# A change to a kernel

A Trainium2 kernel in Tile for eight cores. Each change is traced through the code before it is run; then its result is given, and at the end why.

## The inputs

From the reference program:

~~~python
D_MODEL = 1024
BATCH = 1
SEQ = 256
DEPTH = 1
MEM_LEN = 256
DA_HEADS = 4
DA_QK_DIM = 64
DA_V_DIM = 2 * DA_QK_DIM
DA_QK_WIDTH = DA_HEADS * 2 * DA_QK_DIM
DA_WIDTH = DA_HEADS * DA_V_DIM
Q_BLOCK = 128
HG_HEADS = 4
HG_K = 128
HG_V = 128
HG_WIDTH = HG_HEADS * HG_K
HG_CHUNK = 64
CA_HEADS = 4
CA_DIM = 128
CA_WIDTH = CA_HEADS * CA_DIM
N_BRANCH = 3
IN_WIDTHS = (DA_QK_WIDTH, DA_QK_WIDTH, DA_WIDTH,
             HG_WIDTH, HG_WIDTH, HG_HEADS * HG_V, HG_HEADS * HG_V,
             CA_WIDTH, N_BRANCH * D_MODEL)
IN_TOTAL = sum(IN_WIDTHS)
N_EXPERTS = 16
N_GROUPS = 4
EXPERTS_PER_GROUP = N_EXPERTS // N_GROUPS
TOP_K = 2
D_EXPERT = 512
EPS = 1e-6
kernel_name = "hybrid_diffattn_hgrn2_memxattn_groupmoe"
_drawn_inputs = setup_float32
def setup_float32(seed: int = 0) -> dict:
    key = jax.random.key(0)
    ks = jax.random.split(key, 20)
    f32 = jnp.float32
    D = D_MODEL
    n = lambda k, shape, s: jax.random.normal(k, shape, f32) * s
    return {
        "x": n(ks[0], (BATCH, SEQ, D), 1.0),
        "mem": n(ks[1], (BATCH, MEM_LEN, D), 1.0),
        "g_mix": 1.0 + n(ks[2], (DEPTH, D), 0.02),
        "w_in": n(ks[3], (DEPTH, D, IN_TOTAL), D ** -0.5),
        "da_lambda": n(ks[4], (DEPTH, 4, DA_QK_DIM), 0.1),
        "da_sub_g": 1.0 + n(ks[5], (DEPTH, DA_V_DIM), 0.02),
        "hg_lower_bounds": n(ks[6], (DEPTH, HG_WIDTH), 0.1),
        "hg_out_g": 1.0 + n(ks[7], (DEPTH, HG_V), 0.02),
        "g_mem": 1.0 + n(ks[8], (DEPTH, D), 0.02),
        "w_mem_kv": n(ks[9], (DEPTH, D, 2 * CA_WIDTH), D ** -0.5),
        "w_branch": n(ks[10], (DEPTH, N_BRANCH, DA_WIDTH, D), DA_WIDTH ** -0.5),
        "w_out": n(ks[11], (DEPTH, D, D), 0.5 * D ** -0.5),
        "g_ffn": 1.0 + n(ks[12], (DEPTH, D), 0.02),
        "w_router": n(ks[13], (D, N_EXPERTS), D ** -0.5),
        "router_bias": n(ks[14], (N_EXPERTS,), 0.01),
        "w_exp_gate": n(ks[15], (DEPTH, N_EXPERTS, D, D_EXPERT), D ** -0.5),
        "w_exp_up": n(ks[16], (DEPTH, N_EXPERTS, D, D_EXPERT), D ** -0.5),
        "w_exp_down": n(ks[17], (DEPTH, N_EXPERTS, D_EXPERT, D), 0.5 * D_EXPERT ** -0.5),
        "g_final": 1.0 + n(ks[18], (D,), 0.02),
    }
def setup_float32(seed=0):
    import zlib
    import numpy as np
    out = dict(_drawn_inputs(seed))
    spreads = {}
    factors = {'da_lambda': 58.724,
     'hg_out_g': 20.341,
     'g_mem': 8.0,
     'g_final': 8.447,
     'da_sub_g': 5.471,
     'g_ffn': 3.359}
    for name, (base, spread) in spreads.items():
        noise = np.random.default_rng([zlib.crc32(name.encode()), seed]).standard_normal(out[name].shape)
        drawn = base * np.exp(spread * noise) if base else spread * noise
        out[name] = __import__('jax').numpy.asarray(drawn.astype(out[name].dtype))
    for name, factor in factors.items():
        out[name] = (out[name] * factor).astype(out[name].dtype)
    return out
def setup_inputs():
    return {k: jnp.asarray(v).astype(jnp.bfloat16) for k, v in setup_float32(0).items()}
~~~

## The kernel

This version passes the check below.

~~~python
import numpy as np
from contextlib import ExitStack
from concourse import mybir
import concourse.bass as bass
from concourse.masks import make_identity
BF = mybir.dt.bfloat16
F32 = mybir.dt.float32
U32 = mybir.dt.uint32
ALU = mybir.AluOpType
ACT = mybir.ActivationFunctionType
AX = mybir.AxisListType
GROUPS = [list(range(8))]
EPS = 1e-6
NEG = -1e30
BIG = 1e30
ALL = ("core_a", "core_b", "hbm")
CAP = 64
OFF = 1024
def input_shard_spec():
    return {
        "w_branch": (None, None, None, ALL),
        "w_out": (None, ALL, None),
        "w_exp_gate": (None, ALL, None, None),
        "w_exp_up": (None, ALL, None, None),
        "w_exp_down": (None, ALL, None, None),
    }
SHARE = {"xsrc": "shl8", "w_d0": "hhl8", "w_d1": "shl8", "zs": "xt", "dS": "st", "hs": "st", "gt": "hho8", "ysel": "hE", "xs": "hK", "x2g": "hth", "h2T": "hkk", "aT": "hlf", "x3": "hvv", "PT": "hD", "mgH": "q0"}
def _tables():
    i = np.arange(128)
    s, t = i[:, None], i[None, :]
    cols = [np.eye(128), np.ones((128, 128))]
    for half in (64, 32, 16, 8):
        node = 2 * half
        cols.append((s // node == t // node) & (s % node < half) & (t % node >= half))
    cols.append((s // 8 == t // 8) & (s <= t))
    row = lambda p: p // 64 * 16 + p % 16
    cols.append(row(s) == row(t))
    cols.append(row(s) == np.arange(32)[None, :])
    cols.append(s < t)
    cols.append(t // 16 % 4 == s)
    cols.append(np.broadcast_to(np.arange(CAP)[None, :] - OFF, (128, CAP)))
    shared = np.concatenate([c.astype(np.float32) for c in cols], axis=1)
    percore = np.zeros((8, 128, 517), np.float32)
    for c in range(8):
        h, role = c // 2, c % 2
        if role == 0:
            slope = 2.0 ** (-8.0 * (h + 1) / 4)
            for j in range(2):
                q, k = j * 128 + i[:, None], np.arange(256)[None, :]
                percore[c, :, j * 256:(j + 1) * 256] = np.where(q >= k, -slope * (q - k), NEG)
            percore[c, 0:64, 513] = 0.125
            percore[c, 64:128, 514] = 0.125
        else:
            percore[c, :, 513] = 128 ** -0.5
        percore[c, :, 512] = role
        percore[c, :, 515] = 1 - role
        percore[c, :, 516] = 0.8 * (1 - role)
    return shared, percore
def kernel(tc, ins, outs):
    nc = tc.nc
    out = outs[0]
    shared_np, percore_np = _tables()
    NS = shared_np.shape[1]
    shared_d = nc.inline_tensor(shared_np, name="tab_shared")
    percore_d = nc.inline_tensor(percore_np, name="tab_core")
    pid = nc.partition_id()
    head = pid // 2
    role = pid % 2
    with ExitStack() as ctx:
        cp = ctx.enter_context(tc.sbuf_pool(name="const", bufs=1))
        wp = ctx.enter_context(tc.sbuf_pool(name="wts", bufs=1))
        ap = ctx.enter_context(tc.sbuf_pool(name="act", bufs=1))
        pt = ctx.enter_context(tc.psum_pool(name="pt", bufs=2))
        pm = ctx.enter_context(tc.psum_pool(name="pm", bufs=3))
        pa = ctx.enter_context(tc.psum_pool(name="pa", bufs=3))
        def sb(shape, dt, name):
            return ap.tile(shape, dt, name=name, tag=SHARE.get(name, name))
        ld = nc.sync.dma_start
        x = ins["x"][0]
        mem = ins["mem"][0]
        w_in = ins["w_in"][0].rearrange("(k p) n -> p k n", p=128)
        w_kv = ins["w_mem_kv"][0].rearrange("(k p) n -> p k n", p=128)
        xt = sb([128, 2, 1024], BF, "xt")
        ld(out=xt[:, 0], in_=x[0:128, :])
        gcol = cp.tile([128, 2, 8], BF, name="gcol")
        nc.scalar.dma_start(out=gcol[:, 0, :], in_=ins["g_mix"][0].rearrange("(k p) -> p k", p=128))
        ld(out=xt[:, 1], in_=x[128:256, :])
        cs = cp.tile([128, NS], F32, name="cs")
        def wload(dst, src, off):
            return ld(out=dst, in_=src[:, :, bass.ds(off, 128)])
        def wtile(src, off, name):
            t = wp.tile([128, 8, 128], BF, name=name)
            if src is not None:
                wload(t[:], src, off)
            return t
        w_hf = wtile(w_in, 2048 + head * 128, "w_hf")
        w_hi = wtile(w_in, 2560 + head * 128, "w_hi")
        ld(out=cs[:, 0:256], in_=shared_d[:, 0:256])
        w_hq = wtile(w_in, 1536 + head * 128, "w_hq")
        w_hg = wtile(w_in, 3072 + head * 128, "w_hg")
        w_q = wtile(w_in, head * 128 + role * 3584, "w_q")
        st = sb([128, 2, 1024], BF, "st")
        w_k = wtile(None, 0, "w_k")
        w_v = wtile(None, 0, "w_v")
        for arm in tc.Switch({mybir.EngineType.SP: role}, 2):
            ld(out=st[:], in_=(mem if arm else x).rearrange("(t p) d -> p t d", p=128))
            ld(out=gcol[:, 1, :], in_=ins["g_mem" if arm else "g_mix"][0].rearrange("(k p) -> p k", p=128))
            wload(w_k[:], w_kv if arm else w_in, (0 if arm else 512) + head * 128)
            wload(w_v[:], w_kv if arm else w_in, (512 if arm else 1024) + head * 128)
        pc = cp.tile([128, 517], F32, name="pc")
        ld(out=pc[:], in_=percore_d[bass.ds(pid, 1)].rearrange("o p f -> p (o f)"))
        ld(out=cs[:, 256:], in_=shared_d[:, 256:])
        lamt = cp.tile([128, 4, 64], BF, name="lamt")
        ld(out=lamt[:], in_=ins["da_lambda"][0:1].to_broadcast([128, 4, 64]))
        gd = cp.tile([128, 2], BF, name="gd")
        ld(out=gd[:, 0:1], in_=ins["da_sub_g"][0].rearrange("(p o) -> p o", o=1))
        ld(out=gd[:, 1:2], in_=ins["hg_out_g"][0].rearrange("(p o) -> p o", o=1))
        BR = (1, 0, 2)
        w_gt = [wtile(w_in, 4096 + b * 1024 + pid * 128, f"w_gt{b}") for b in BR]
        w_br = wp.tile([128, 12, 128], BF, name="w_br")
        ld(out=w_br[:], in_=ins["w_branch"][0].rearrange("b (h p) n -> p (b h) n", p=128))
        w_o = wp.tile([128, 1024], BF, name="w_o")
        ld(out=w_o[:], in_=ins["w_out"][0])
        g4 = cp.tile([4, 2, 256], BF, name="g4")
        for j, gv in enumerate((ins["g_ffn"][0], ins["g_final"][:])):
            ld(out=g4[:, j, :], in_=gv.rearrange("(q f) -> q f", q=4))
        w_rt = wp.tile([128, 8, 16], BF, name="w_rt")
        ld(out=w_rt[:], in_=ins["w_router"].rearrange("(k p) e -> p k e", p=128))
        rb = cp.tile([32, 16], BF, name="rb")
        ld(out=rb[:], in_=ins["router_bias"][:].unsqueeze(0).to_broadcast([32, 16]))
        w_g = wp.tile([128, 2, 8, 512], BF, name="w_g")
        w_u = wp.tile([128, 2, 8, 512], BF, name="w_u")
        w_d = []
        chunks = []
        def after(i, j):
            tc.add_manual_dep(i.ins, j.ins.name, mybir.DependencyInfo(mybir.DependencyClass.Sync, mybir.DependencyReason.DATA), reason="pace")
        def wchunk(dst, src, dep=None):
            i = ld(out=dst, in_=src)
            if len(chunks) >= 2:
                after(i, chunks[-2])
            if dep is not None:
                after(i, dep)
            chunks.append(i)
        wsrc = []
        for e in range(2):
            for (wt, nm) in ((w_g, "w_exp_gate"), (w_u, "w_exp_up")):
                v = ins[nm][0, e].rearrange("(k p) n -> p k n", p=128)
                for q in range(2):
                    wsrc.append((wt[:, e, q * 4:q * 4 + 4], v[:, q * 4:q * 4 + 4]))
        def load_next(n, dep=None):
            for _ in range(n):
                if len(chunks) < 8:
                    wchunk(*wsrc[len(chunks)], dep)
                else:
                    e, q = (len(chunks) - 8) // 2, len(chunks) % 2
                    v = ins["w_exp_down"][0, e].rearrange("(k p) n -> p k n", p=128)
                    if q == 0:
                        w_d.append(sb([128, 4, 1024], BF, f"w_d{e}"))
                    wchunk(w_d[e][:, q * 2:q * 2 + 2], v[:, q * 2:q * 2 + 2], dep)
        load_next(6)
        o = 0
        def take(n):
            nonlocal o
            o += n
            return cs[:, o - n:o]
        ident = take(128)
        ones = take(128)
        masks = take(512)
        dmask = take(128)
        bsum = take(128)
        bsum32 = take(32)
        ltri = take(128)
        qsel = take(128)
        iota = take(CAP)
        halfc = pc[:, 512:513]
        yall = [sb([128, 8, 2, 128], BF, n) for n in ("yallH", "yallA0", "yallA1")]
        xrcv = sb([128, 8, 256], F32, "xrcv")
        hall = sb([128, 8, 256], BF, "hall")
        call = sb([128, 2, 16], F32, "call")
        zr = sb([128, 8, 256], BF, "zr")
        oall = [sb([128, 4, 256], BF, f"oall{t}") for t in range(2)]
        shared = [t[:] for t in yall] + [xrcv[:], hall[:], call[:], zr[:]] + [t[:] for t in oall]
        cc = ctx.enter_context(tc.collective(replica_groups=GROUPS, shared_outs=shared, sems=10))
        sems = list(cc.sems)
        def bcast8(dst, src, **pat):
            rs = sems.pop(0)
            inc = cc.remote_dma_broadcast_einops(dst, src, remote_sem=rs, **pat)
            return lambda: cc.wait_inc(rs, inc, acquire=[dst])
        ctx.enter_context(tc.manual_schedule(engines={mybir.EngineType.PE, mybir.EngineType.DVE, mybir.EngineType.Activation, mybir.EngineType.Pool}))
        V, G, A, T = nc.vector, nc.gpsimd, nc.scalar, nc.tensor
        wz = cp.tile([128, 512], BF, name="wz")
        V.memset(wz[:], 0.0)
        identb = cp.tile([128, 128], BF, name="identb")
        make_identity(nc, identb[:])
        mhalf = cp.tile([128, 1], F32, name="mhalf")
        G.memset(mhalf[:], -0.5)
        AT = sb([128, 6, 128], F32, "hAT")
        G.memset(AT[:, 4], 0.0)
        def warm(n):
            psw = pt.tile([128, 512], F32, name="psw", tag="pt")
            for i in range(n):
                T.matmul(psw[:], lhsT=wz[:, 0:128], rhs=wz[:], start=True, stop=True)
        def rsq_ts(dst, ss, n, mul=1.0):
            V.tensor_scalar(out=dst, in0=ss, scalar1=mul / n, scalar2=mul * EPS, op0=ALU.mult, op1=ALU.add)
        def rsq_pow(dst):
            G.tensor_tensor(out=dst, in0=dst, in1=mhalf[0:dst.shape[0]].to_broadcast(list(dst.shape)), op=ALU.pow)
        def gscale(out_, in_, s):
            G.tensor_scalar(out=out_, in0=in_, scalar1=s, scalar2=0.0, op0=ALU.mult, op1=ALU.add)
        def square(src, ss, scale=1.0):
            junk = ap.tile([128, 1024], BF, name="junk", tag="junk", bufs=2)
            n = src.shape[1]
            A.activation(junk[:, 0:n], src, ACT.Square, accum_out=ss, scale=scale)
        class Split:
            def __init__(self, src, hi, lo, g, name):
                self.src, self.hi, self.lo, self.g, self.name = src, hi, lo, g, name
                self.ps, self.prod = {}, []
            def tr(self, j, c):
                self.ps[j, c] = (pa if c else pt).tile([128, 4, 128], BF, name="ps_t", tag="pa" if c else "pt")
                for k in range(c * 4, c * 4 + 4):
                    T.transpose(self.ps[j, c][:, k - c * 4], self.src[:, j, k * 128:(k + 1) * 128], identb[:])
            def mul(self, j, c):
                sl = slice(c * 4, c * 4 + 4)
                if c == 0:
                    self.prod.append(ap.tile([128, 8, 128], F32, name="prod_" + self.name, tag="prod", bufs=2))
                V.tensor_tensor(out=self.prod[j][:, sl], in0=self.ps[j, c][:], in1=self.g[:, sl].unsqueeze(2).to_broadcast([128, 4, 128]), op=ALU.mult)
            def high(self, j, c):
                sl = slice(c * 4, c * 4 + 4)
                A.copy(self.hi[:, sl, j], self.prod[j][:, sl])
            def low(self, j, c, eng):
                sl = slice(c * 4, c * 4 + 4)
                eng.tensor_tensor(out=self.lo[:, sl, j], in0=self.prod[j][:, sl], in1=self.hi[:, sl, j], op=ALU.subtract)
        def mmT(ps, w, a, q):
            for k in range(8):
                T.matmul(ps, lhsT=w[:, k], rhs=a[q][:, k], start=(k == 0 and q == 0), stop=(k == 7 and q == 1))
        def mmN(ps, w, a, j, q):
            for k in range(8):
                T.matmul(ps, lhsT=a[q][:, k] if j is None else a[q][:, k, j], rhs=w[:, k], start=(k == 0 and q == 0 and not j), stop=(k == 7 and q == 1 and j != 0))
        def bc_diag(r, name):
            dg = ap.tile([128, 2, 128], F32, name="dg_" + name, tag="dg", bufs=1)
            for j in range(2):
                gscale(dg[:, j], ident, r[:, j:j + 1])
            return dg
        def bc_mm(dg):
            ps = pt.tile([128, 2, 128], F32, name="ps_bc", tag="pt")
            T.matmul(ps[:], lhsT=ones, rhs=dg[:], start=True, stop=True)
            return ps
        hhl8 = sb([128, 2, 8, 2, 128], BF, "hhl8")
        hx = (hhl8[:, 0], hhl8[:, 1])
        shl8 = sb([128, 2, 8, 2, 128], BF, "shl8")
        hs_ = (shl8[:, 0], shl8[:, 1])
        hho8 = sb([128, 2, 8, 128], BF, "hho8")
        ho = (hho8[:, 0], hho8[:, 1])
        R = sb([128, 2, 128], F32, "R")
        Rf = R[:].rearrange("p a b -> p (a b)")
        Rs = sb([128, 2, 128], F32, "Rs")
        rcol = sb([128, 2], F32, "rcol")
        rs_ = sb([128, 2], F32, "rs_")
        ssx = sb([128, 2], F32, "ssx")
        sss = sb([128, 2], F32, "sss")
        X = Split(xt, hx[0], hx[1], gcol[:, 0], "x")
        Y = Split(st, hs_[0], hs_[1], gcol[:, 1], "s")
        warm(5)
        for j in range(2):
            square(xt[:, j], ssx[:, j:j + 1])
        for j in range(2):
            for c in range(2):
                X.tr(j, c)
                X.mul(j, c)
                X.high(j, c)
        rsq_ts(rcol[:], ssx[:], 1024)
        rsq_pow(rcol[:])
        dgx = bc_diag(rcol, "x")
        for j in range(2):
            for c in range(2):
                X.low(j, c, V)
        for q in range(2):
            V.tensor_copy(out=ho[q], in_=hx[q][:, :, bass.ds(role, 1), :].rearrange("p k o t -> p k (o t)"))
        psf = pm.tile([128, 256], F32, name="ps_f", tag="pm")
        psi = pm.tile([128, 2, 128], F32, name="ps_i", tag="pm")
        mmT(psf[:], w_hf, hx, 0)
        for j in range(2):
            mmN(psi[:, j], w_hi, hx, j, 0)
        mmT(psf[:], w_hf, hx, 1)
        psbx = bc_mm(dgx)
        A.copy(R[:], psbx[:])
        for j in range(2):
            mmN(psi[:, j], w_hi, hx, j, 1)
        Ro = sb([128, 128], F32, "Ro")
        ro = sb([128, 1], F32, "ro")
        z = sb([128, 256], F32, "hz")
        V.tensor_tensor(out=z[:], in0=psf[:], in1=Rf, op=ALU.mult)
        V.tensor_copy(out=Ro[:], in_=R[:, bass.ds(role, 1), :].rearrange("p o t -> p (o t)"))
        V.tensor_copy(out=ro[:], in_=rcol[:, bass.ds(role, 1)])
        th = sb([128, 256], F32, "hth")
        A.activation(th[:], z[:], ACT.Tanh, scale=0.5)
        kk = sb([128, 256], F32, "hkk")
        G.tensor_scalar(out=kk[:], in0=th[:], scalar1=-0.25, scalar2=0.25, op0=ALU.mult, op1=ALU.add)
        kko = sb([128, 128], F32, "hkko")
        G.tensor_copy(out=kko[:], in_=kk[:, bass.ds(role * 128, 128)])
        thc = sb([128, 256], F32, "hthc")
        V.tensor_scalar(out=thc[:], in0=th[:], scalar1=-0.99999988, scalar2=None, op0=ALU.max)
        vv = sb([128, 2, 128], F32, "hvv")
        for j in range(2):
            A.activation(vv[:, j], psi[:, j], ACT.Copy, scale=rcol[:, j:j + 1])
        vo = sb([128, 128], F32, "hvo")
        G.tensor_copy(out=vo[:], in_=vv[:, bass.ds(role, 1), :].rearrange("p o t -> p (o t)"))
        psq_ = pm.tile([128, 128], F32, name="ps_hq", tag="pm")
        for q in range(2):
            mmT(psq_[:], w_hq, ho, q)
        zq = sb([128, 128], F32, "hzq")
        V.tensor_tensor(out=zq[:], in0=psq_[:], in1=Ro[:], op=ALU.mult)
        eq = sb([128, 128], F32, "heq")
        A.activation(eq[:], zq[:], ACT.Tanh, scale=0.5)
        psg_ = pm.tile([128, 128], F32, name="ps_hg", tag="pm")
        for q in range(2):
            mmN(psg_[:], w_hg, ho, None, q)
        for j in range(2):
            for c in range(2):
                Y.tr(j, c)
        gz = sb([128, 128], F32, "hgz")
        V.tensor_scalar(out=gz[:], in0=psg_[:], scalar1=ro[:], scalar2=None, op0=ALU.mult)
        sg = sb([128, 128], F32, "hsg")
        A.activation(sg[:], gz[:], ACT.Tanh, scale=0.5)
        lf = sb([128, 256], F32, "hlf")
        A.activation(lf[:], thc[:], ACT.Ln, bias=0.5, scale=0.5)
        qq = sb([128, 128], F32, "hqq")
        V.scalar_tensor_tensor(out=qq[:], in0=eq[:], scalar=1.0, in1=zq[:], op0=ALU.add, op1=ALU.mult)
        V.scalar_tensor_tensor(out=sg[:], in0=sg[:], scalar=1.0, in1=gz[:], op0=ALU.add, op1=ALU.mult)
        for j in range(2):
            for c in range(2):
                Y.mul(j, c)
                Y.high(j, c)
        for j in range(2):
            square(st[:, j], sss[:, j:j + 1])
        psqa = pm.tile([128, 256], F32, name="ps_q", tag="pm")
        for q in range(2):
            mmT(psqa[:], w_q, hx, q)
        Y.low(0, 0, G)
        Y.low(0, 1, G)
        Y.low(1, 0, V)
        Y.low(1, 1, V)
        q0 = sb([128, 256], F32, "q0")
        V.tensor_tensor(out=q0[:], in0=psqa[:], in1=Rf, op=ALU.mult)
        qm = sb([128, 2, 256], F32, "qm")
        psk = pm.tile([128, 256], F32, name="ps_k", tag="pm")
        psv = pm.tile([128, 2, 128], F32, name="ps_v", tag="pm")
        mmT(psk[:], w_k, hs_, 0)
        for j in range(2):
            mmN(psv[:, j], w_v, hs_, j, 0)
        lfo = sb([128, 128], F32, "hlfo")
        V.tensor_copy(out=lfo[:], in_=lf[:, bass.ds(role * 128, 128)])
        bo = sb([128, 128], F32, "hbo")
        V.tensor_tensor_scan(out=bo[:], data0=lfo[:], data1=lfo[:], initial=0.0, op0=ALU.add, op1=ALU.bypass)
        b1 = sb([128, 128], F32, "hb1")
        V.tensor_tensor_scan(out=b1[:], data0=lf[:, 0:128], data1=lf[:, 0:128], initial=0.0, op0=ALU.add, op1=ALU.bypass)
        D = sb([128, 5, 128], F32, "hD")
        for l, hf in enumerate((64, 32, 16, 8, 4)):
            v = bo[:].rearrange("p (n w) -> p n w", w=max(2 * hf, 8))
            w = v.shape[2]
            (G if l in (0, 2) else V).tensor_tensor(
                out=D[:, l].rearrange("p (n w) -> p n w", w=w), in0=v,
                in1=v[:, :, hf - 1:hf].to_broadcast([128, 128 // w, w]), op=ALU.subtract)
        rsq_ts(rs_[:], sss[:], 1024)
        rsq_pow(rs_[:])
        dgs = bc_diag(rs_, "s")
        for m in range(2):
            gscale(qm[:, m], q0[:], pc[:, 513 + m:514 + m])
        mmT(psk[:], w_k, hs_, 1)
        psbs = bc_mm(dgs)
        for j in range(2):
            mmN(psv[:, j], w_v, hs_, j, 1)
        E = sb([128, 4, 128], F32, "hE")
        Q = sb([128, 6, 128], F32, "hQ")
        K = sb([128, 6, 128], F32, "hK")
        A.activation(D[:, 0:4], D[:, 0:4], ACT.Abs)
        A.copy(Rs[:], psbs[:])
        A.activation(E[:], D[:, 0:4], ACT.Exp, scale=-1.0)
        kT = sb([128, 256], F32, "kT")
        V.tensor_tensor(out=kT[:], in0=psk[:], in1=Rs[:].rearrange("p a b -> p (a b)"), op=ALU.mult)
        A.activation(K[:, 4], D[:, 4], ACT.Exp, scale=-1.0)
        A.activation(K[:, 5], b1[:], ACT.Exp, bias=b1[:, 127:128], scale=-1.0)
        A.activation(Q[:, 4], D[:, 4], ACT.Exp)
        A.activation(Q[:, 5], bo[:], ACT.Exp)
        G.tensor_tensor(out=K[:, 4], in0=K[:, 4], in1=kko[:], op=ALU.mult)
        G.tensor_tensor(out=K[:, 5], in0=K[:, 5], in1=kk[:, 0:128], op=ALU.mult)
        av = sb([128, 2, 128], F32, "av")
        for j in range(2):
            A.activation(av[:, j], psv[:, j], ACT.Copy, scale=rs_[:, j:j + 1])
        gt = sb([128, 3, 256], F32, "gt")
        gq = []
        for b in range(3):
            for q in range(2):
                for k in range(8):
                    gq.append((b, q, k))
        gps = {}
        def gates(n):
            for _ in range(min(n, len(gq))):
                b, q, k = gq.pop(0)
                if q == 0 and k == 0:
                    gps[b] = pm.tile([128, 256], F32, name="ps_gt", tag="pm")
                T.matmul(gps[b][:], lhsT=w_gt[b][:, k], rhs=hx[q][:, k], start=(k == 0 and q == 0), stop=(k == 7 and q == 1))
        def gate_out(b):
            V.tensor_tensor(out=gt[:, b], in0=gps[b][:], in1=Rf, op=ALU.mult)
            A.activation(gt[:, b], gt[:, b], ACT.Tanh, scale=0.5)
        gdf = cp.tile([128, 2], F32, name="gdf")
        G.tensor_scalar(out=gdf[:, 0:1], in0=gd[:, 0:1], scalar1=pc[:, 516:517], scalar2=halfc, op0=ALU.mult, op1=ALU.add)
        gscale(gdf[:, 1:2], gd[:, 1:2], 0.5)
        lp = cp.tile([128, 2, 64], F32, name="lp")
        G.tensor_tensor(out=lp[:], in0=lamt[:, 0:4:2, :], in1=lamt[:, 1:4:2, :], op=ALU.mult)
        lsum = cp.tile([128, 2], F32, name="lsum")
        V.tensor_reduce(out=lsum[:], in_=lp[:], axis=AX.X, op=ALU.add)
        lexp = cp.tile([128, 2], F32, name="lexp")
        A.activation(lexp[:], lsum[:], ACT.Exp)
        nlam = cp.tile([128, 1], F32, name="nlam")
        G.tensor_tensor(out=nlam[:], in0=lexp[:, 1:2], in1=lexp[:, 0:1], op=ALU.subtract)
        G.tensor_scalar(out=nlam[:], in0=nlam[:], scalar1=1.0, scalar2=-0.2, op0=ALU.mult, op1=ALU.add)
        gscale(nlam[:], nlam[:], pc[:, 515:516])
        S = sb([128, 2, 2, 256], F32, "dS")
        mx = sb([128, 2, 2], F32, "dmx")
        l2 = sb([128, 2, 2], F32, "dl2")
        psS = []
        for j in range(2):
            gates(4)
            psS.append(pa.tile([128, 2, 256], F32, name="psS", tag="pa"))
            for m in range(2):
                T.matmul(psS[j][:, m], lhsT=qm[:, m, j * 128:(j + 1) * 128], rhs=kT[:], start=True, stop=True)
        V.tensor_tensor(out=Q[:, 0:4], in0=E[:], in1=qq[:].unsqueeze(1).to_broadcast([128, 4, 128]), op=ALU.mult)
        V.tensor_tensor(out=K[:, 0:4], in0=E[:], in1=kko[:].unsqueeze(1).to_broadcast([128, 4, 128]), op=ALU.mult)
        for j in range(2):
            V.tensor_tensor(out=S[:, j], in0=psS[j][:], in1=pc[:, j * 256:(j + 1) * 256].unsqueeze(1).to_broadcast([128, 2, 256]), op=ALU.add)
            V.tensor_reduce(out=mx[:, j], in_=S[:, j], axis=AX.X, op=ALU.max, negate=True)
            for m in range(2):
                A.activation(S[:, j, m], S[:, j, m], ACT.Exp, bias=mx[:, j, m:m + 1], accum_out=l2[:, j, m:m + 1])
        gates(4)
        psA = pa.tile([128, 4, 128], F32, name="psA", tag="pa")
        for l in range(4):
            T.matmul(psA[:, l], lhsT=K[:, l], rhs=Q[:, l], start=True, stop=True)
        V.tensor_tensor(out=Q[:, 4], in0=Q[:, 4], in1=qq[:], op=ALU.mult)
        V.scalar_tensor_tensor(out=Q[:, 5], in0=Q[:, 5], scalar=halfc, in1=qq[:], op0=ALU.mult, op1=ALU.mult)
        gates(4)
        psB = pa.tile([128, 2, 128], F32, name="psB", tag="pa")
        for l in range(2):
            T.matmul(psB[:, l], lhsT=K[:, 4 + l], rhs=Q[:, 4 + l], start=True, stop=True)
        V.tensor_tensor(out=AT[:, 0:4], in0=psA[:], in1=masks.rearrange("p (a b) -> p a b", a=4), op=ALU.mult)
        V.copy_predicated(AT[:, 4], dmask.bitcast(U32), psB[:, 0])
        A.copy(AT[:, 5], psB[:, 1])
        gates(8)
        pso = pa.tile([128, 128], F32, name="pso", tag="pa")
        for l in range(6):
            T.matmul(pso[:], lhsT=AT[:, l], rhs=vv[:, 0] if l == 5 else vo[:], start=(l == 0), stop=(l == 5))
        li = sb([128, 2, 2], F32, "dli")
        V.reciprocal(li[:], l2[:])
        rat = sb([128, 2], F32, "drat")
        V.scalar_tensor_tensor(out=rat[:], in0=li[:, :, 1], scalar=nlam[:], in1=l2[:, :, 0], op0=ALU.mult, op1=ALU.mult)
        pvt = pa.tile([128, 2, 2, 128], F32, name="pvt", tag="pa")
        PT = sb([128, 2, 2, 128], F32, "PT")
        for j in range(2):
            V.scalar_tensor_tensor(out=S[:, j, 0], in0=S[:, j, 1], scalar=rat[:, j:j + 1], in1=S[:, j, 0], op0=ALU.mult, op1=ALU.add)
        ssh = sb([128, 1], F32, "ssh")
        square(pso[:], ssh[:])
        for j in range(2):
            for c in range(2):
                T.transpose(pvt[:, j, c], S[:, j, 0, c * 128:(c + 1) * 128], ident)
        rsq_ts(ssh[:], ssh[:], 128)
        rsq_pow(ssh[:])
        V.tensor_copy(out=PT[:, 0], in_=pvt[:, 0])
        A.copy(PT[:, 1], pvt[:, 1])
        gates(6)
        gate_out(0)
        yb = sb([128, 128], F32, "yb")
        V.scalar_tensor_tensor(out=yb[:], in0=pso[:], scalar=ssh[:], in1=sg[:], op0=ALU.mult, op1=ALU.mult)
        pvo = pa.tile([128, 2, 128], F32, name="pvo", tag="pa")
        for j in range(2):
            for c in range(2):
                T.matmul(pvo[:, j], lhsT=PT[:, j, c], rhs=av[:, c], start=(c == 0), stop=(c == 1))
        ysrc = sb([128, 3, 2, 128], BF, "ysrc")
        psth = pa.tile([128, 128], F32, name="psth", tag="pa")
        T.transpose(psth[:], yb[:], ident)
        A.activation(ysrc[:, 0, 0], psth[:], ACT.Copy, scale=gdf[:, 1:2])
        ssa = sb([128, 2], F32, "ssa")
        for j in range(2):
            square(pvo[:, j], ssa[:, j:j + 1], scale=li[:, j, 0:1])
        V.scalar_tensor_tensor(out=ysrc[:, 0, 1], in0=psth[:], scalar=gdf[:, 1:2], in1=ysrc[:, 0, 0], op0=ALU.mult, op1=ALU.subtract)
        got_h = bcast8(yall[0][:], ysrc[:, 0], repeat="R p h f -> S p R h f")
        rsq_ts(ssa[:], ssa[:], 128)
        rsq_pow(ssa[:])
        gates(10)
        gate_out(1)
        V.tensor_scalar(out=ssa[:], in0=ssa[:], scalar1=pc[:, 515:516], scalar2=halfc, op0=ALU.mult, op1=ALU.add)
        V.tensor_tensor(out=ssa[:], in0=ssa[:], in1=li[:, :, 0], op=ALU.mult)
        ya = sb([128, 2, 128], F32, "ya")
        A.activation(ya[:, 0], pvo[:, 0], ACT.Copy, scale=ssa[:, 0:1])
        V.tensor_scalar(out=ya[:, 1], in0=pvo[:, 1], scalar1=ssa[:, 1:2], scalar2=None, op0=ALU.mult)
        psta = pa.tile([128, 2, 128], F32, name="psta", tag="pa")
        for j in range(2):
            T.transpose(psta[:, j], ya[:, j], ident)
        A.activation(ysrc[:, 1:3, 0], psta[:], ACT.Copy, scale=gdf[:, 0:1])
        V.scalar_tensor_tensor(out=ysrc[:, 1:3, 1], in0=psta[:], scalar=gdf[:, 0:1], in1=ysrc[:, 1:3, 0], op0=ALU.mult, op1=ALU.subtract)
        got_a = [bcast8(yall[1 + j][:], ysrc[:, 1 + j], repeat="R p h f -> S p R h f") for j in range(2)]
        gates(48)
        gate_out(2)
        qselb = cp.tile([4, 128], BF, name="qselb")
        G.tensor_copy(out=qselb[:], in_=qsel[0:4])
        ident4 = cp.tile([128, 128], BF, name="ident4")
        gscale(ident4[:], ident, 0.25)
        w_rf = wp.tile([128, 8, 16], F32, name="w_rf")
        G.tensor_copy(out=w_rf[:], in_=w_rt[:])
        rbp = cp.tile([32, 16], F32, name="rbp")
        G.tensor_scalar(out=rbp[:], in0=rb[:], scalar1=1.0, scalar2=0.5, op0=ALU.mult, op1=ALU.add)
        m1 = sb([32, 8], F32, "m1")
        G.memset(m1[:], NEG)
        ltrib = cp.tile([128, 128], BF, name="ltrib")
        G.tensor_copy(out=ltrib[:], in_=ltri)
        onesb = cp.tile([128, 128], BF, name="onesb")
        G.tensor_copy(out=onesb[:], in_=ones)
        offb = cp.tile([128, 128], BF, name="offb")
        gscale(offb[:], ident, -float(OFF))
        psq = pt.tile([128, 512], F32, name="psq", tag="pt")
        T.matmul(psq[:], lhsT=qselb[:], rhs=g4[:].rearrange("q j f -> q (j f)"), start=True, stop=True)
        gPf = cp.tile([128, 2, 256], F32, name="gPf")
        A.copy(gPf[:].rearrange("p j f -> p (j f)"), psq[:])
        pso_ = []
        for t in range(2):
            for c in range(2):
                ps = (pa if t else pm).tile([128, 512], F32, name=f"ps_o{t}{c}", tag="pa" if t else "pm")
                T.matmul(ps[:], lhsT=ident4[:], rhs=xt[:, t, c * 512:(c + 1) * 512], start=True, stop=False)
                pso_.append(ps)
        got_h()
        psb = pt.tile([128, 2, 128], F32, name="ps_b", tag="pt")
        for h in range(4):
            for q in range(2):
                T.matmul(psb[:], lhsT=w_br[:, 4 + h], rhs=yall[0][:, 2 * h:2 * h + 2, q, :],
                         start=(h == 0 and q == 0), stop=(h == 3 and q == 1))
        mgH = sb([128, 256], F32, "mgH")
        V.scalar_tensor_tensor(out=mgH[:], in0=gt[:, 0], scalar=1.0, in1=psb[:].rearrange("p a b -> p (a b)"), op0=ALU.add, op1=ALU.mult)
        xsrc = sb([128, 2, 1024], F32, "xsrc")
        A2A = dict(rearrange="R (S a) (q f) -> S (q a) R f", sizes={"S": 8, "a": 16, "q": 4, "f": 256})
        psbs_ = []
        for t in range(2):
            got_a[t]()
            psbs_.append(pt.tile([128, 2, 128], F32, name="ps_b", tag="pt"))
            for b in range(2):
                for h in range(4):
                    for q in range(2):
                        bm = T.matmul(psbs_[t][:, b], lhsT=w_br[:, b * 8 + h], rhs=yall[1 + t][:, 2 * h + b, q, :],
                                      start=(h == 0 and q == 0), stop=(h == 3 and q == 1))
        load_next(1, bm)
        got_x = []
        for t in range(2):
            tsl = slice(t * 128, (t + 1) * 128)
            mg = sb([128, 3, 128], F32, f"mg{t}")
            V.scalar_tensor_tensor(out=mg[:, 0:2], in0=gt[:, 1:3, tsl], scalar=1.0, in1=psbs_[t][:], op0=ALU.add, op1=ALU.mult)
            V.tensor_tensor(out=mg[:, 2], in0=mg[:, 0], in1=mgH[:, tsl], op=ALU.add)
            V.tensor_tensor(out=mg[:, 2], in0=mg[:, 2], in1=mg[:, 1], op=ALU.add)
            mhl = sb([128, 2, 128], BF, f"mhl{t}")
            A.copy(mhl[:, 0], mg[:, 2])
            V.tensor_tensor(out=mhl[:, 1], in0=mg[:, 2], in1=mhl[:, 0], op=ALU.subtract)
            for q in range(2):
                for c in range(2):
                    T.matmul(pso_[t * 2 + c][:], lhsT=mhl[:, q], rhs=w_o[:, c * 512:(c + 1) * 512], start=False, stop=(q == 1))
            V.tensor_scalar(out=xsrc[:, t, 0:512], in0=pso_[t * 2][:], scalar1=0.5, scalar2=None, op0=ALU.mult)
            A.activation(xsrc[:, t, 512:1024], pso_[t * 2 + 1][:], ACT.Copy, scale=0.5)
            got_x.append(bcast8(xrcv[t * 64:(t + 1) * 64], xsrc[:, t], **A2A))
        warm(7)
        for g in got_x:
            g()
        xs = sb([128, 2, 256], F32, "xs")
        x2 = sb([128, 256], F32, "x2")
        psx = pm.tile([128, 256], F32, name="psx", tag="pm")
        for r in range(3):
            T.matmul(psx[:], lhsT=ident, rhs=xrcv[:, r], start=(r == 0), stop=(r == 2))
        load_next(2, V.tensor_tensor(out=xs[:], in0=xrcv[:, 3:5], in1=xrcv[:, 5:7], op=ALU.add))
        V.tensor_tensor(out=xs[:, 0], in0=xs[:, 0], in1=xrcv[:, 7], op=ALU.add)
        V.tensor_tensor(out=xs[:, 0], in0=xs[:, 0], in1=xs[:, 1], op=ALU.add)
        V.tensor_tensor(out=x2[:], in0=psx[:], in1=xs[:, 0], op=ALU.add)
        ss2 = sb([128, 1], F32, "ss2")
        square(x2[:], ss2[:])
        x2g = sb([128, 256], F32, "x2g")
        V.tensor_tensor(out=x2g[:], in0=x2[:], in1=gPf[:, 0], op=ALU.mult)
        pst = pa.tile([128, 2, 128], F32, name="ps_ht", tag="pa")
        for c in range(2):
            T.transpose(pst[:, c], x2g[:, c * 128:(c + 1) * 128], ident)
        psn = pt.tile([128, 2], F32, name="psn", tag="pt")
        T.matmul(psn[0:32, 1:2], lhsT=bsum32, rhs=ss2[:], start=True, stop=True)
        T.matmul(psn[:, 0:1], lhsT=bsum, rhs=ss2[:], start=True, stop=True)
        r32 = sb([32, 1], F32, "r32")
        h2T = sb([128, 2, 4, 32], F32, "h2T")
        perm = lambda c: (h2T[:, c].rearrange("p q (t a) -> p q t a", t=2), pst[:, c].rearrange("p (t q a) -> p q t a", t=2, q=4))
        A.copy(*perm(0))
        rsq_ts(r32[:], psn[0:32, 1:2], 1024, mul=4.0)
        rsq_pow(r32[:])
        A.copy(*perm(1))
        r2 = sb([128, 1], F32, "r2")
        rsq_ts(r2[:], psn[:, 0:1], 1024)
        rsq_pow(r2[:])
        psl = pt.tile([32, 16], F32, name="psl", tag="pt")
        n = 0
        for c in range(2):
            for q in range(4):
                T.matmul(psl[:], lhsT=h2T[:, c, q], rhs=w_rf[:, q * 2 + c], start=(n == 0), stop=(n == 7))
                n += 1
        sc = sb([32, 16], F32, "sc")
        A.activation(sc[:], psl[:], ACT.Tanh, scale=r32[:])
        nr32 = sb([32, 1], F32, "nr32")
        V.tensor_scalar(out=nr32[:], in0=r32[:], scalar1=-2.0, scalar2=None, op0=ALU.mult)
        sel = sb([32, 4, 4], F32, "sel")
        i_sel = V.scalar_tensor_tensor(out=sel[:].rearrange("p a b -> p (a b)"), in0=sc[:], scalar=0.5, in1=rbp[:], op0=ALU.mult, op1=ALU.add)
        se = sb([32, 4, 4], F32, "se")
        sef = se[:].rearrange("p a b -> p (a b)")
        A.activation(sef, psl[:], ACT.Exp, scale=nr32[:])
        V.tensor_reduce(out=m1[:, 0:4], in_=sel[:], axis=AX.X, op=ALU.max)
        h2b = sb([128, 256], BF, "h2b")
        A.activation(h2b[:], x2g[:], ACT.Copy, scale=r2[:])
        got_hall = bcast8(hall[:], h2b[:], repeat="R (b a) f -> S (R a) b f", sizes={"a": 16, "b": 8})
        V.tensor_scalar(out=sef, in0=sef, scalar1=1.0, scalar2=None, op0=ALU.add)
        sel2 = sb([32, 4, 4], F32, "sel2")
        V.match_replace(out=sel2[:].rearrange("p a b -> p (a b)"), in_to_replace=m1[:], in_values=sel[:].rearrange("p a b -> p (a b)"), imm_value=NEG)
        V.reciprocal(sef, sef)
        m2 = sb([32, 4], F32, "m2")
        V.tensor_reduce(out=m2[:], in_=sel2[:], axis=AX.X, op=ALU.max)
        gs = sb([32, 4], F32, "gs")
        V.tensor_tensor(out=gs[:], in0=m1[:, 0:4], in1=m2[:], op=ALU.add)
        eqm = sb([32, 4, 4], F32, "eqm")
        V.tensor_tensor(out=eqm[:], in0=sel[:], in1=m2[:].unsqueeze(2).to_broadcast([32, 4, 4]), op=ALU.is_ge)
        gm = sb([32, 1], F32, "gm")
        V.tensor_reduce(out=gm[:], in_=gs[:], axis=AX.X, op=ALU.max)
        V.tensor_tensor(out=eqm[:], in0=eqm[:], in1=se[:], op=ALU.mult)
        wsum = sb([32, 4], F32, "wsum")
        V.tensor_reduce(out=wsum[:], in_=eqm[:], axis=AX.X, op=ALU.add)
        V.tensor_scalar(out=wsum[:], in0=wsum[:], scalar1=1e-36, scalar2=None, op0=ALU.max)
        V.reciprocal(wsum[:], wsum[:])
        V.scalar_tensor_tensor(out=wsum[:], in0=gs[:], scalar=gm[:], in1=wsum[:], op0=ALU.is_ge, op1=ALU.mult)
        cw = sb([32, 4, 4], F32, "cw")
        V.tensor_tensor(out=cw[:], in0=eqm[:], in1=wsum[:].unsqueeze(2).to_broadcast([32, 4, 4]), op=ALU.mult)
        got_call = bcast8(call[:], cw[:].rearrange("p a b -> p (a b)"), repeat="R (t a) e -> S (R a) t e", sizes={"a": 16, "t": 2})
        got_hall()
        got_call()
        mskb = sb([128, 2, 2], BF, "mskb")
        i_cmy = V.tensor_scalar(out=mskb[:], in0=call[:, :, bass.ds(pid * 2, 2)], scalar1=0.0, scalar2=None, op0=ALU.is_gt)
        load_next(3, i_cmy)
        cmyb = sb([128, 2, 2], BF, "cmyb")
        V.tensor_copy(out=cmyb[:], in_=call[:, :, bass.ds(pid * 2, 2)])
        psp = pt.tile([128, 2, 2], F32, name="psp", tag="pt")
        T.matmul(psp[:], lhsT=ltrib[:], rhs=mskb[:], start=True, stop=False)
        T.matmul(psp[:], lhsT=offb[:], rhs=mskb[:], start=False, stop=False)
        T.matmul(psp[:, 1], lhsT=onesb[:], rhs=mskb[:, 0], start=False, stop=True)
        sel1 = sb([128, 2, 2, CAP], BF, "sel1")
        V.tensor_tensor(out=sel1[:].rearrange("p t e c -> p (t e) c"), in0=iota.unsqueeze(1).to_broadcast([128, 4, CAP]),
                        in1=psp[:].rearrange("p t e -> p (t e)").unsqueeze(2).to_broadcast([128, 4, CAP]), op=ALU.is_equal)
        zs = sb([128, 2, 1024], BF, "zs")
        hv = hall[:].rearrange("p (t q) f -> p t (q f)", t=2)
        hs = sb([128, 8, 2, CAP], BF, "hs")
        for c in range(2):
            ps = pm.tile([128, 4, 128], F32, name="ps_g", tag="pm")
            for k in range(4):
                for t in range(2):
                    T.matmul(ps[:, k], lhsT=hv[:, t, (c * 4 + k) * 128:(c * 4 + k + 1) * 128], rhs=sel1[:, t], start=(t == 0), stop=(t == 1))
            (A.copy if c else V.tensor_copy)(hs[:, c * 4:c * 4 + 4].rearrange("p a b c -> p (a b c)"), ps[:].rearrange("p a b -> p (a b)"))
        pst2 = pt.tile([128, 2, 128], BF, name="ps_sc", tag="pt")
        for t in range(2):
            T.transpose(pst2[:, t], sel1[:, t].rearrange("p e c -> p (e c)"), identb[:])
        psw_ = pt.tile([128, 1], F32, name="ps_cw", tag="pt")
        for e in range(2):
            for t in range(2):
                T.matmul(psw_[e * CAP:(e + 1) * CAP, :], lhsT=sel1[:, t, e], rhs=cmyb[:, t, e:e + 1], start=(t == 0), stop=(t == 1))
        scT = sb([128, 2, 128], BF, "scT")
        V.tensor_copy(out=scT[:], in_=pst2[:])
        wslot = sb([128, 1], F32, "wslot")
        V.tensor_copy(out=wslot[:], in_=psw_[:])
        aT = sb([128, 2, 4, CAP], BF, "aT")
        ysel = sb([128, 1024], BF, "ysel")
        psd = [pm.tile([128, 512], F32, name=f"ps_d{c}", tag="pm") for c in range(2)]
        for e in range(2):
            psg = pa.tile([128, 2, 4, CAP], F32, name="psg", tag="pa")
            for j, wt in enumerate((w_g, w_u)):
                for f in range(4):
                    for k in range(8):
                        T.matmul(psg[:, j, f], lhsT=wt[:, e, k, f * 128:(f + 1) * 128], rhs=hs[:, k, e], start=(k == 0), stop=(k == 7))
            ex = ap.tile([128, 4, CAP], F32, name="ex", tag="ex", bufs=2)
            A.activation(ex[:], psg[:, 0], ACT.Silu)
            V.tensor_tensor(out=aT[:, e], in0=ex[:], in1=psg[:, 1], op=ALU.mult)
        for c in range(2):
            for e in range(2):
                for f in range(4):
                    T.matmul(psd[c][e * CAP:(e + 1) * CAP, :], lhsT=aT[:, e, f], rhs=w_d[e][:, f, c * 512:(c + 1) * 512], start=(f == 0), stop=(f == 3))
            if c:
                A.activation(ysel[:, 512:1024], psd[c][:], ACT.Copy, scale=wslot[:])
            else:
                V.tensor_scalar(out=ysel[:, 0:512], in0=psd[c][:], scalar1=wslot[:], scalar2=None, op0=ALU.mult)
        for c in range(2):
            for t in range(2):
                ps = pa.tile([128, 512], F32, name="ps_z", tag="pa")
                T.matmul(ps[:], lhsT=scT[:, t], rhs=ysel[:, c * 512:(c + 1) * 512], start=True, stop=True)
                (A.copy if t else V.tensor_copy)(zs[:, t, c * 512:(c + 1) * 512], ps[:])
        got_z = bcast8(zr[:], zs[:].rearrange("p t d -> p (t d)"), rearrange="R (S a) (b f) -> S (b a) R f", sizes={"S": 8, "a": 16, "b": 8, "f": 256})
        warm(7)
        got_z()
        psz = pm.tile([128, 256], F32, name="psz", tag="pm")
        for r in range(8):
            T.matmul(psz[:], lhsT=identb[:], rhs=zr[:, r], start=(r == 0), stop=(r == 7))
        x3 = sb([128, 256], F32, "x3")
        V.tensor_tensor(out=x3[:], in0=psz[:], in1=x2[:], op=ALU.add)
        ss3 = sb([128, 1], F32, "ss3")
        square(x3[:], ss3[:])
        psn3 = pt.tile([128, 1], F32, name="psn3", tag="pt")
        T.matmul(psn3[:], lhsT=bsum, rhs=ss3[:], start=True, stop=True)
        r3 = sb([128, 1], F32, "r3")
        rsq_ts(r3[:], psn3[:], 1024)
        rsq_pow(r3[:])
        ob = sb([128, 256], BF, "ob")
        V.scalar_tensor_tensor(out=ob[:], in0=x3[:], scalar=r3[:], in1=gPf[:, 1], op0=ALU.mult, op1=ALU.mult)
        got_o = [bcast8(oall[t][:], ob[t * 64:(t + 1) * 64], repeat="R (b a) f -> S (R a) b f", sizes={"a": 16, "b": 4}) for t in range(2)]
        for t in range(2):
            got_o[t]()
            (nc.scalar if t else nc.sync).dma_start(out=out[0][t * 128:(t + 1) * 128], in_=oall[t][:].rearrange("p q f -> p (q f)"))
~~~

## The check

Each version is built for the chip and then run in the instruction-level simulator with its race detector on. The run must end, and the outputs must be finite and agree with the reference within bounds. A version can fail by a data race, a semaphore race, a deadlock, NaN or inf, wrong values, a read of memory that it has not written, or a refusal by the build. The simulator fills memory that was never written with NaN and refuses most reads of bytes that still belong to an earlier tile. Tile gives a tile its slot at its first write; tiles of one tag take their slots in the order in which the code first writes them, while other ready work may be reordered; a deadlock over slots is found when the kernel is built.

## Change 1, to the kernel above

~~~diff
--- before.py
+++ after.py
@@ -644,54 +644,80 @@
         T.matmul(psp[:], lhsT=ltrib[:], rhs=mskb[:], start=True, stop=False)
         T.matmul(psp[:], lhsT=offb[:], rhs=mskb[:], start=False, stop=False)
         T.matmul(psp[:, 1], lhsT=onesb[:], rhs=mskb[:, 0], start=False, stop=True)
-        sel1 = sb([128, 2, 2, CAP], BF, "sel1")
-        V.tensor_tensor(out=sel1[:].rearrange("p t e c -> p (t e) c"), in0=iota.unsqueeze(1).to_broadcast([128, 4, CAP]),
-                        in1=psp[:].rearrange("p t e -> p (t e)").unsqueeze(2).to_broadcast([128, 4, CAP]), op=ALU.is_equal)
+        cnt = sb([1, 2, 2], F32, "cnt")
+        psc = pt.tile([1, 2, 2], F32, name="psc", tag="pt")
+        T.matmul(psc[:], lhsT=onesb[:, 0:1], rhs=mskb[:], start=True, stop=True)
         zs = sb([128, 2, 1024], BF, "zs")
         hv = hall[:].rearrange("p (t q) f -> p t (q f)", t=2)
+        sel1 = sb([128, 2, 2, CAP], BF, "sel1")
         hs = sb([128, 8, 2, CAP], BF, "hs")
-        for c in range(2):
-            ps = pm.tile([128, 4, 128], F32, name="ps_g", tag="pm")
-            for k in range(4):
-                for t in range(2):
-                    T.matmul(ps[:, k], lhsT=hv[:, t, (c * 4 + k) * 128:(c * 4 + k + 1) * 128], rhs=sel1[:, t], start=(t == 0), stop=(t == 1))
-            (A.copy if c else V.tensor_copy)(hs[:, c * 4:c * 4 + 4].rearrange("p a b c -> p (a b c)"), ps[:].rearrange("p a b -> p (a b)"))
-        pst2 = pt.tile([128, 2, 128], BF, name="ps_sc", tag="pt")
-        for t in range(2):
-            T.transpose(pst2[:, t], sel1[:, t].rearrange("p e c -> p (e c)"), identb[:])
-        psw_ = pt.tile([128, 1], F32, name="ps_cw", tag="pt")
-        for e in range(2):
-            for t in range(2):
-                T.matmul(psw_[e * CAP:(e + 1) * CAP, :], lhsT=sel1[:, t, e], rhs=cmyb[:, t, e:e + 1], start=(t == 0), stop=(t == 1))
         scT = sb([128, 2, 128], BF, "scT")
-        V.tensor_copy(out=scT[:], in_=pst2[:])
         wslot = sb([128, 1], F32, "wslot")
-        V.tensor_copy(out=wslot[:], in_=psw_[:])
         aT = sb([128, 2, 4, CAP], BF, "aT")
         ysel = sb([128, 1024], BF, "ysel")
-        psd = [pm.tile([128, 512], F32, name=f"ps_d{c}", tag="pm") for c in range(2)]
-        for e in range(2):
-            psg = pa.tile([128, 2, 4, CAP], F32, name="psg", tag="pa")
-            for j, wt in enumerate((w_g, w_u)):
-                for f in range(4):
-                    for k in range(8):
-                        T.matmul(psg[:, j, f], lhsT=wt[:, e, k, f * 128:(f + 1) * 128], rhs=hs[:, k, e], start=(k == 0), stop=(k == 7))
-            ex = ap.tile([128, 4, CAP], F32, name="ex", tag="ex", bufs=2)
-            A.activation(ex[:], psg[:, 0], ACT.Silu)
-            V.tensor_tensor(out=aT[:, e], in0=ex[:], in1=psg[:, 1], op=ALU.mult)
-        for c in range(2):
+        def moe_pass(slot, between=None):
+            V.tensor_tensor(out=sel1[:].rearrange("p t e c -> p (t e) c"), in0=iota.unsqueeze(1).to_broadcast([128, 4, CAP]),
+                            in1=slot.rearrange("p t e -> p (t e)").unsqueeze(2).to_broadcast([128, 4, CAP]), op=ALU.is_equal)
+            for c in range(2):
+                ps = pm.tile([128, 4, 128], F32, name="ps_g", tag="pm")
+                for k in range(4):
+                    for t in range(2):
+                        T.matmul(ps[:, k], lhsT=hv[:, t, (c * 4 + k) * 128:(c * 4 + k + 1) * 128], rhs=sel1[:, t], start=(t == 0), stop=(t == 1))
+                (A.copy if c else V.tensor_copy)(hs[:, c * 4:c * 4 + 4].rearrange("p a b c -> p (a b c)"), ps[:].rearrange("p a b -> p (a b)"))
+            pst2 = pt.tile([128, 2, 128], BF, name="ps_sc", tag="pt")
+            for t in range(2):
+                T.transpose(pst2[:, t], sel1[:, t].rearrange("p e c -> p (e c)"), identb[:])
+            psw_ = pt.tile([128, 1], F32, name="ps_cw", tag="pt")
             for e in range(2):
-                for f in range(4):
-                    T.matmul(psd[c][e * CAP:(e + 1) * CAP, :], lhsT=aT[:, e, f], rhs=w_d[e][:, f, c * 512:(c + 1) * 512], start=(f == 0), stop=(f == 3))
-            if c:
-                A.activation(ysel[:, 512:1024], psd[c][:], ACT.Copy, scale=wslot[:])
-            else:
-                V.tensor_scalar(out=ysel[:, 0:512], in0=psd[c][:], scalar1=wslot[:], scalar2=None, op0=ALU.mult)
-        for c in range(2):
-            for t in range(2):
-                ps = pa.tile([128, 512], F32, name="ps_z", tag="pa")
-                T.matmul(ps[:], lhsT=scT[:, t], rhs=ysel[:, c * 512:(c + 1) * 512], start=True, stop=True)
-                (A.copy if t else V.tensor_copy)(zs[:, t, c * 512:(c + 1) * 512], ps[:])
+                for t in range(2):
+                    T.matmul(psw_[e * CAP:(e + 1) * CAP, :], lhsT=sel1[:, t, e], rhs=cmyb[:, t, e:e + 1], start=(t == 0), stop=(t == 1))
+            V.tensor_copy(out=scT[:], in_=pst2[:])
+            V.tensor_copy(out=wslot[:], in_=psw_[:])
+            extra = between() if between else None
+            psd = [pm.tile([128, 512], F32, name=f"ps_d{c}", tag="pm") for c in range(2)]
+            for e in range(2):
+                psg = pa.tile([128, 2, 4, CAP], F32, name="psg", tag="pa")
+                for j, wt in enumerate((w_g, w_u)):
+                    for f in range(4):
+                        for k in range(8):
+                            T.matmul(psg[:, j, f], lhsT=wt[:, e, k, f * 128:(f + 1) * 128], rhs=hs[:, k, e], start=(k == 0), stop=(k == 7))
+                ex = ap.tile([128, 4, CAP], F32, name="ex", tag="ex", bufs=2)
+                A.activation(ex[:], psg[:, 0], ACT.Silu)
+                V.tensor_tensor(out=aT[:, e], in0=ex[:], in1=psg[:, 1], op=ALU.mult)
+            for c in range(2):
+                for e in range(2):
+                    for f in range(4):
+                        T.matmul(psd[c][e * CAP:(e + 1) * CAP, :], lhsT=aT[:, e, f], rhs=w_d[e][:, f, c * 512:(c + 1) * 512], start=(f == 0), stop=(f == 3))
+                if c:
+                    A.activation(ysel[:, 512:1024], psd[c][:], ACT.Copy, scale=wslot[:])
+                else:
+                    V.tensor_scalar(out=ysel[:, 0:512], in0=psd[c][:], scalar1=wslot[:], scalar2=None, op0=ALU.mult)
+            for c in range(2):
+                for t in range(2):
+                    z_ = zs[:, t, c * 512:(c + 1) * 512]
+                    ps = pa.tile([128, 512], F32, name="ps_z", tag="pa")
+                    T.matmul(ps[:], lhsT=scT[:, t], rhs=ysel[:, c * 512:(c + 1) * 512], start=True, stop=True)
+                    if between is None:
+                        V.tensor_tensor(out=z_, in0=ps[:], in1=z_, op=ALU.add)
+                    else:
+                        (A.copy if t else V.tensor_copy)(z_, ps[:])
+            return extra
+        def overflow():
+            V.tensor_copy(out=slots[:], in_=psp[:])
+            V.tensor_copy(out=cnt[:], in_=psc[:])
+            V.tensor_tensor(out=cnt[:, 0], in0=cnt[:, 0], in1=cnt[:, 1], op=ALU.add)
+            V.tensor_scalar(out=over[:], in0=cnt[:, 0], scalar1=float(CAP) + 0.5, scalar2=None, op0=ALU.is_ge)
+            V.tensor_tensor(out=over[:, 0:1], in0=over[:, 0:1], in1=over[:, 1:2], op=ALU.max)
+            return {e: nc.engines[e].value_load(over[0:1, 0:1], min_val=0, max_val=1) for e in
+                    (mybir.EngineType.PE, mybir.EngineType.DVE, mybir.EngineType.Activation)}
+        slots = sb([128, 2, 2], F32, "slots")
+        over = sb([1, 2], mybir.dt.int32, "over")
+        more = moe_pass(psp[:], overflow)
+        for arm in tc.Switch(more, 2):
+            if arm:
+                for _ in range(256 // CAP - 1):
+                    V.tensor_scalar(out=slots[:], in0=slots[:], scalar1=-float(CAP), scalar2=None, op0=ALU.add)
+                    moe_pass(slots[:])
         got_z = bcast8(zr[:], zs[:].rearrange("p t d -> p (t d)"), rearrange="R (S a) (b f) -> S (b a) R f", sizes={"S": 8, "a": 16, "b": 8, "f": 256})
         warm(7)
         got_z()
~~~

### Trace

1. The diff, in order.
- It adds `cnt = sb([1, 2, 2], F32, "cnt")`, a small SBUF tile.
- It adds `psc = pt.tile([1, 2, 2], F32, name="psc", tag="pt")` and a matmul of `onesb[:, 0:1]` with `mskb`. This is one more PSUM tile of tag `pt`, written between `psp` and `pst2`.
- It moves the allocation of `sel1`. `zs`, `hs`, `scT`, `wslot`, `aT` and `ysel` stay single tiles outside the new function.
- It wraps the gather, the experts and the scatter in `moe_pass(slot, between)`. `between` is called after the copies into `scT` and `wslot`. When `between` is None, `zs` is accumulated.
- It adds `overflow()`, which reads `psp` into `slots` and `psc` into `cnt`, forms `over` and loads it on PE, DVE and Activation.
- It adds `slots`, `over` and a two-arm `tc.Switch` whose second arm runs three more passes.

2. Operands of the count.
The matmul has K = 128 and M = 1. Its moving operand is `mskb`, [128, 2, 2] BF, written by `i_cmy`. `onesb` was written on Pool by `G.tensor_copy(out=onesb[:], in_=ones)`.
The output is 1 partition by 4 fp32 with `start=True, stop=True`, so it is a complete group in its own tile. On the zeroing of `has_written`, the Trainium skill (PSUM) says that a first matmul clears one bank's bits in the quadrants it writes. Two live tiles never share a bank, so `psp` is untouched. This closes.

3. Arithmetic of the count.
`cnt[:, 0] + cnt[:, 1]` gives [1, 2], the token count per expert. The test `is_ge` against 64.5 writes 0 or 1 into int32 `over`, and a max leaves the flag in `over[0:1, 0:1]`. The loads use `min_val=0, max_val=1`. All bytes are written before they are read, and every operand of these DVE operations after the copies is in SBUF. This closes.

4. Meaning of the passes.
A selected token holds rank - 1024, and `iota` runs from -1024 to -961, so pass 0 takes ranks 0 to 63. After one subtraction of 64 a token of rank 64 holds -1024, after two rank 128, after three rank 192, so four passes cover 256 ranks. An unselected token holds a count of at least 0, at lowest -192 after three subtractions, and never matches. The values are right, and `z_` is added to only after pass 0 has written all of `zs`.

5. Slots of tag `pt`.
The pool is `tc.psum_pool(name="pt", bufs=2)`. The order of first writes from the router on is `psn`, `psl`, `psp`, `psc`, `pst2`, `psw_`.
`psn` is last read by the two `rsq_ts` calls and `psl` by the `Exp` activation. Both precede the `psp` matmuls, so those slots come free. `psp` takes one and `psc` the other. Both of the two slots are then held.
In the old code `psp` had one free partner slot for `pst2`, and `psw_` took the slot of `psp` after the `sel1` comparison, its only reader. Question: who frees a slot for `pst2` now?

6. Readers of the two holders.
`psp` is read by the `sel1` comparison at the head of `moe_pass(psp[:], overflow)`, and again by `V.tensor_copy(out=slots[:], in_=psp[:])` in `overflow`. `psc` is read only by `V.tensor_copy(out=cnt[:], in_=psc[:])` in `overflow`. A tile's release depends on all its accessors, so neither slot is free before those two copies are done.

7. Where those copies stand on DVE.
The traced DVE order in pass 0 is:
- the `sel1` comparison;
- the copy into `hs` for c = 0;
- `V.tensor_copy(out=scT[:], in_=pst2[:])`;
- `V.tensor_copy(out=wslot[:], in_=psw_[:])`;
- then, through `extra = between() if between else None`, the copies into `slots` and `cnt`.

The kernel enters `tc.manual_schedule(engines={...PE, ...DVE, ...Activation, ...Pool})`, which names DVE and PE. It is read here as keeping each named engine in written order. The Trainium skill (PSUM) adds that the VectorE queue is strict FIFO.

8. Walking the cycle.
PE runs the `psp` matmuls, the `psc` matmul and the 16 gather matmuls into two `ps_g` tiles, which fit in `pm`'s 3 slots. It then reaches `T.transpose(pst2[:, 0], ...)`, the first write of `pst2`. That write needs a `pt` slot.
The slots belong to `psp`, waiting for the `slots` copy, and `psc`, waiting for the `cnt` copy. On DVE both stand behind the `scT` copy, which reads `pst2`. The `scT` copy waits for the transposes, the transposes wait for a slot, and the slot waits for a copy behind `scT`. This is a closed cycle, and no data value enters it.

9. Could reordering break it?
If the DVE copies were free to move, `slots` and `cnt` need only the finished `psp` and `psc` matmuls and could run ahead of `scT`; both slots would then come free. The only thing that forbids it is `manual_schedule` with DVE in its set, whose body is left out. The enclosing code interleaves `gates(n)` by hand with other engines' work, which suggests that written order is kept. The cycle stands under that reading.

10. `psw_`.
It is the fourth in the chain and needs a second slot. Its reader, the `wslot` copy, also precedes the `cnt` copy, so even one freed slot would leave a second cycle through `psc` unless `pst2` had been released. After `pst2` is read into `scT`, its slot could serve `psw_`. The one certain block is thus at `pst2`.

11. Remaining places.
`pm` in one pass uses two `ps_g`, then two `psd`. The `ps_g` tiles are read into `hs` before `psd` is written, so 3 slots suffice. `pa` uses two `psg` and four `ps_z`, each read before its slot is needed again.
In the arm, passes rewrite `sel1`, `hs`, `scT`, `aT` and `ysel`, and Tile's dependency tracking orders these reuses. `slots` in the arm is SBUF, so the three later passes hold no `pt` tile beyond `pst2` and `psw_` and would fit. `got_z` reads `zs` after the Switch. SBUF growth is three tiles of a few bytes each. None of these fails.

12. Weighing.
The one fault is the `pt` pool: two slots, both held by `psp` and `psc` until DVE copies that stand behind the reader of the third tile. It is independent of data and would be met when the kernel is built, before any simulated value. The remaining doubt is whether the written DVE order binds. The forecast is a deadlock over PSUM slots.

Verdict before the run: it deadlocks (chance of passing: 9 in 100).

### Result

The version deadlocked.

~~~text
concourse.bass_interp.DeadlockException: Deadlock detected!
Tile ps_sc_930 (needed by I-931, InstMatmult from kernel.py::669) is waiting for a slot of tag 'pt' of pool 'pt' (bufs=2); all of that tag's slots are held by psc_898, psp_893.
If the tiles on a line above must be live at the same time, raise bufs= for their tag or give some of them another tag.
Core 0, ins I-932, InstMatmult from kernel.py::669 deadlocked waiting for instruction I-931, InstMatmult from kernel.py::669 to start in instruction I-932
Core 0, ins I-934, InstMatmult from kernel.py::673 deadlocked waiting for instruction I-931, InstMatmult from kernel.py::669 to start in instruction I-934
Core 0, ins I-934, InstMatmult from kernel.py::673 deadlocked waiting for instruction I-932, InstMatmult from kernel.py::669 to start in instruction I-934
Core 0, ins I-935, InstMatmult from kernel.py::673 deadlocked waiting for instruction I-934, InstMatmult from kernel.py::673 to start in instruction I-935
Core 0, ins I-936, InstMatmult from kernel.py::673 deadlocked waiting for instruction I-935, InstMatmult from kernel.py::673 to start in instruction I-936
Core 0, ins I-937, InstMatmult from kernel.py::673 deadlocked waiting for instruction I-935, InstMatmult from kernels/tile_own_8
~~~

## Trying a fix

Step 8 of the trace found this fault: `ps_sc_930`, needed by I-931 (`InstMatmult`, kernel.py::669), is `pst2`; `psc_898` and `psp_893` hold both `pt` slots. The copies into `slots` and `cnt` must precede the `scT` copy; ahead of `moe_pass` they also free a slot for `psw_`.

~~~diff
--- before.py
+++ after.py
@@ -648,4 +648,7 @@
         psc = pt.tile([1, 2, 2], F32, name="psc", tag="pt")
         T.matmul(psc[:], lhsT=onesb[:, 0:1], rhs=mskb[:], start=True, stop=True)
+        slots = sb([128, 2, 2], F32, "slots")
+        V.tensor_copy(out=slots[:], in_=psp[:])
+        V.tensor_copy(out=cnt[:], in_=psc[:])
         zs = sb([128, 2, 1024], BF, "zs")
         hv = hall[:].rearrange("p (t q) f -> p t (q f)", t=2)
@@ -704,6 +707,4 @@
             return extra
         def overflow():
-            V.tensor_copy(out=slots[:], in_=psp[:])
-            V.tensor_copy(out=cnt[:], in_=psc[:])
             V.tensor_tensor(out=cnt[:, 0], in0=cnt[:, 0], in1=cnt[:, 1], op=ALU.add)
             V.tensor_scalar(out=over[:], in0=cnt[:, 0], scalar1=float(CAP) + 0.5, scalar2=None, op0=ALU.is_ge)
@@ -711,5 +712,4 @@
             return {e: nc.engines[e].value_load(over[0:1, 0:1], min_val=0, max_val=1) for e in
                     (mybir.EngineType.PE, mybir.EngineType.DVE, mybir.EngineType.Activation)}
-        slots = sb([128, 2, 2], F32, "slots")
         over = sb([1, 2], mybir.dt.int32, "over")
         more = moe_pass(psp[:], overflow)
~~~

Both copies need only finished matmuls, and the `sel1` comparison, now the last reader of `psp`, needs no later tile. Thus `pst2` and `psw_` each find one of the two `pt` slots. No tile or byte is added. The new risk is what the deadlock hid: three `value_load` calls and a `tc.Switch` over PE, DVE and Activation under `manual_schedule`, with tiles reused inside the arm. The arm uses no Pool work, so a pass is likely. Chance of passing: 82 in 100.

The patched version passed the check.

The run confirms that the build gets past the circular wait and that the outputs agree; it does not show that the second arm ran, and it was not on a chip. The patch cures the fault. "must precede" is too strong: one free slot for `pst2` is enough, since `psw_` can follow in it. Moving both copies was tested only together. The `sel1` comparison now stands behind both copies on DVE.

## Why change 1 failed

The rule that decides the case is that a slot of a tag comes free only after the last accessor of the tile in it. Here `pt` has `bufs=2`, and the written DVE order puts the last accessors of both holders, the copies into `slots` and `cnt`, behind the `scT` copy, which needs the third tile.

In the kernel before the change `psp` had one reader after its matmuls, the `sel1` comparison, ahead of the gather; `pst2` took the other slot and `psw_` could follow.

On a chip. The build stops while the instructions are being ordered, so no program exists and nothing reaches a chip.

The trace in hindsight. Step 8 decided it. Step 9 rested on the unseen body of `manual_schedule`; the result fits its reading that the written order binds.

Step 10 holds: it names a second cycle only "unless `pst2` had been released", and with one slot free that exception would apply. By the printed order, moving one of the two copies may have been enough (not run).

The patched version passed, which agrees with the counts for `pm` and `pa` in step 11. For the arm that holds only as far as the build, since nothing printed shows that an expert had more than 64 tokens.

To carry over. When a change adds a tile to a tag, or a later access to a tile already there, list the tag's tiles in first-write order. For each tile that needs a slot, check that at least one holder can reach its last access without waiting for that tile, whether directly or through the written order of an engine.
